# A change to a kernel

A Trainium2 kernel in Tile for eight cores. Each change is traced through the code before it is run; then its result is given, and at the end why.

## The inputs

From the reference program:

~~~python
D_MODEL = 1024
BATCH = 1
SEQ = 2048
DEPTH = 2
N_MIXERS = 2
CONV_K = 4
EPS = 1e-6
M_INNER = 2 * D_MODEL
M_HEADS = 4
M_DV = M_INNER // M_HEADS
M_DK = M_DV // 2
M_CHUNK = 64
R_WIDTH = 3 * D_MODEL // 2
R_BLOCKS = 8
R_BS = R_WIDTH // R_BLOCKS
LRU_C = 8.0
N_A = (DEPTH + 1) // 2
N_B = DEPTH // 2
kernel_name = "hybrid_mlstm_rglru_trunk"
_drawn_inputs = setup_float32
def setup_float32(seed: int = 0) -> dict:
    key = jax.random.key(0)
    ks = iter(jax.random.split(key, 32))
    nrm = lambda shape, scale: jax.random.normal(next(ks), shape, jnp.float32) * scale
    i_w = 3 * M_INNER + 2 * M_HEADS
    lam_u = jax.random.uniform(next(ks), (N_B, R_WIDTH), jnp.float32, 0.9, 0.999)
    sig = lam_u ** (1.0 / LRU_C)
    b_f = jnp.broadcast_to(jnp.linspace(3.0, 6.0, M_HEADS, dtype=jnp.float32), (N_A, M_HEADS))
    return {
        "x": nrm((BATCH, SEQ, D_MODEL), 1.0),
        "ln_g": 1.0 + nrm((DEPTH, D_MODEL), 0.05),
        "final_g": 1.0 + nrm((D_MODEL,), 0.05),
        "m_w_in": nrm((N_A, D_MODEL, i_w), D_MODEL ** -0.5),
        "m_conv_w": nrm((N_A, CONV_K, M_INNER), CONV_K ** -0.5),
        "m_conv_b": nrm((N_A, M_INNER), 0.02),
        "m_w_q": nrm((N_A, M_HEADS, M_DV, M_DK), M_DV ** -0.5),
        "m_w_k": nrm((N_A, M_HEADS, M_DV, M_DK), M_DV ** -0.5),
        "m_w_v": nrm((N_A, M_HEADS, M_DV, M_DV), M_DV ** -0.5),
        "m_b_i": nrm((N_A, M_HEADS), 0.1),
        "m_b_f": b_f + nrm((N_A, M_HEADS), 0.1),
        "m_norm_w": 1.0 + nrm((N_A, M_INNER), 0.05),
        "m_skip": 1.0 + nrm((N_A, M_INNER), 0.05),
        "m_w_out": nrm((N_A, M_INNER, D_MODEL), M_INNER ** -0.5),
        "r_w_in": nrm((N_B, D_MODEL, 2 * R_WIDTH), D_MODEL ** -0.5),
        "r_conv_w": nrm((N_B, CONV_K, R_WIDTH), CONV_K ** -0.5),
        "r_conv_b": nrm((N_B, R_WIDTH), 0.02),
        "r_w_a": nrm((N_B, R_BLOCKS, R_BS, R_BS), R_BS ** -0.5),
        "r_b_a": nrm((N_B, R_WIDTH), 0.02),
        "r_w_x": nrm((N_B, R_BLOCKS, R_BS, R_BS), R_BS ** -0.5),
        "r_b_x": nrm((N_B, R_WIDTH), 0.02),
        "r_lam": jnp.log(sig / (1.0 - sig)),
        "r_w_out": nrm((N_B, R_WIDTH, D_MODEL), R_WIDTH ** -0.5),
    }
def setup_float32(seed=0):
    import zlib
    import numpy as np
    out = dict(_drawn_inputs(seed))
    spreads = {}
    factors = {'m_conv_b': 3.146,
     'm_b_i': 200.0,
     'm_skip': 3.378,
     'r_b_a': 52.608,
     'r_b_x': 23.994,
     'm_norm_w': 3.182}
    for name, (base, spread) in spreads.items():
        noise = np.random.default_rng([zlib.crc32(name.encode()), seed]).standard_normal(out[name].shape)
        drawn = base * np.exp(spread * noise) if base else spread * noise
        out[name] = __import__('jax').numpy.asarray(drawn.astype(out[name].dtype))
    for name, factor in factors.items():
        out[name] = (out[name] * factor).astype(out[name].dtype)
    return out
def setup_inputs():
    return {k: jnp.asarray(v).astype(jnp.bfloat16) for k, v in setup_float32(0).items()}
~~~

## The kernel

This version passes the check below. Parts that the changes do not touch are left out, as marked.

~~~python
import numpy as np
import ml_dtypes
from concourse import mybir
import concourse.bass as bass
from concourse.libnrt import PhysicalAddress, get_dma_mask_from_physical
from concourse.replica_groups import logical_to_physical_core_id
BF = mybir.dt.bfloat16
F32 = mybir.dt.float32
AL = mybir.AluOpType
AF = mybir.ActivationFunctionType
AX = mybir.AxisListType
PSUM = bass.MemoryType.PSUM
GROUPS = [list(range(8))]
EPS = 1e-6
NEG = -1e30
def input_shard_spec():
    return {"x": (None, ("core_a", "core_b", "hbm"), None)}
def kernel(tc, ins, outs):
    nc = tc.nc
    V, S, G, PE, SY = nc.vector, nc.scalar, nc.gpsimd, nc.tensor, nc.sync
    out = outs[0]
    x = ins["x"]
    tblv = np.zeros((8, 128, 137), np.float32)
    for p in range(8):
        tblv[p, :, 0] = 1.0 if p > 0 else 0.0
        tblv[p, :, 1 + p] = 1.0
        tblv[p, p // 2, 9:] = 1.0
# ... lines 28 to 40 left out
    ET = mybir.EngineType
    ORD = {ET.PE, ET.Activation, ET.DVE, ET.Pool}
    ctxs = []
    def pool(name, bufs, space=None):
        p = tc.tile_pool(name=name, bufs=bufs, space=space) if space is not None else tc.tile_pool(name=name, bufs=bufs)
        ctxs.append(p)
        return p.__enter__()
    cp = pool("const", 1)
    wpool = pool("wts", 5)
# ... lines 50 to 54 left out
    def ps(name, cols=512):
        return pmm.tile([128, 512], F32, name=name, tag="mm")
    def xchg(out_ap, in_ap, **kw):
        with tc.collective(replica_groups=GROUPS, shared_outs=[out_ap], sems=1) as cc:
            inc = cc.remote_dma_broadcast_einops(out_ap, in_ap, remote_sem=cc.sems[0], **kw)
            cc.wait_inc(cc.sems[0], inc, acquire=[out_ap])
            return cc.last_trigger
    xt = act.tile([128, 2, 1024], BF, name="xt")
    ident = cp.tile([128, 128], BF, name="ident")
    pr = cp.tile([128, 2, 128], BF, name="pr")
    tbl = cp.tile([128, 137], F32, name="tbl")
    wgt = cp.tile([128, 8, 8], BF, name="wgt")
    wg2 = cp.tile([128, 8, 36], BF, name="wg2")
    bif = cp.tile([4, 2], BF, name="bif")
    cstt = cp.tile([128, 128], F32, name="cstt")
    selt = cp.tile([68, 524], BF, name="selt")
    gbf = cp.tile([128, 1024], BF, name="gbf")
    lg = cp.tile([16, 128], BF, name="lg")
    SY.dma_start(out=xt[:, 0, :], in_=x[0, 0:128, :])
    S.dma_start(out=xt[:, 1, :], in_=x[0, 128:256, :])
    S.dma_start(out=ident[:], in_=id_d[:, :])
    def ploads(eng, col, items):
        r0 = 0
        for a, n in items:
            a = a.rearrange("j (t p) -> (j t) p", p=128) if len(a.shape) == 2 else a.rearrange("(t p) -> t p", p=128)
            eng.dma_start(out=pr[r0:r0 + n, col, :], in_=a)
            r0 += n
    SY.dma_start(out=lg[:], in_=ins["ln_g"].rearrange("j (t p) -> (j t) p", p=128))
# ... lines 83 to 87 left out
    G.dma_start(out=tbl[:], in_=tbl_d[bass.ds(pid, 1), :, :].rearrange("o p f -> p (o f)"))
    def wload(src, shape, nm, split=2, tag=None, eng=None, after=None):
        t = act.tile(shape, BF, name=nm, tag=tag) if tag else wpool.tile(shape, BF, name=nm, tag="w")
        if after is not None:
            V.tensor_copy(t[:, 0::shape[1] // split, 0:1], after.unsqueeze(1).broadcast_to((128, split, 1)))
        n = shape[1] // split
        for i in range(split):
            (eng or SY).dma_start(out=t[:, i * n:(i + 1) * n, :], in_=src[:, i * n:(i + 1) * n, :])
        return t
    win = ins["m_w_in"][0]
    def winchunk(base, j, nm, split=2):
        return wload(win[:, base + j * 512: base + (j + 1) * 512].rearrange("(k p) f -> p k f", p=128), [128, 8, 512], nm, split)
    wo0 = winchunk(4096, 0, "wo", 4)
    wxm = [winchunk(0, 0, "wxm", 4)]
    SY.dma_start(out=selt[:], in_=sel_d[:, :])
    SY.dma_start(out=cstt[:], in_=cst_d[:, :])
    wxm.append(winchunk(0, 1, "wxm", 4))
    wxm.append(winchunk(0, 2, "wxm", 4))
    SY.dma_start(out=gbf[:], in_=ins["final_g"][:].partition_broadcast(128))
    mhalf = cp.tile([128, 4], F32, name="mhalf")
    V.memset(mhalf[:], -0.5)
    ones = cp.tile([128, 4], BF, name="ones")
    V.memset(ones[:], 1.0)
    onesf = cp.tile([4, 256], F32, name="onesf")
    V.memset(onesf[:], 1.0)
    def sumsq(xin, ss, c, n, dve=False):
        if dve:
            V.scalar_tensor_tensor(u1[:, 0, 0:n], xin, 1.0, xin, AL.mult, AL.mult, accum_out=ss[:, c:c + 1])
        else:
            junk = tmp.tile([128, 1024], BF, name="junk", tag="junk", bufs=1)
            S.activation(junk[:, 0:n], xin, AF.Square, accum_out=ss[:, c:c + 1])
    def rfinish(ss, parts):
        if parts == 2:
            V.tensor_tensor(ss[:, 0:1], ss[:, 0:1], ss[:, 3:4], AL.add)
        V.tensor_scalar(ss[:, 1:2], ss[:, 0:1], 1.0 / 1024, EPS, AL.mult, AL.add)
        G.tensor_tensor(ss[:, 2:3], ss[:, 1:2], mhalf[:, 0:1], AL.pow)
        return ss[:, 2:3]
    def transp8(src):
        p = ptr.tile([128, 8, 128], BF, name="ptrt", tag="tr")
        for k in range(8):
            PE.transpose(p[:, k, :], src[:, k * 128:(k + 1) * 128], ident[:])
        return p
    prm = cp.tile([128, 112], F32, name="prm")
    lgT = cp.tile([128, 16], F32, name="lgT")
    def params1():
        p = ptr.tile([128, 8, 128], BF, name="ptrt", tag="tr")
        PE.transpose(p[:, 0, 0:112], pr[0:112, 0, :], ident[0:112, 0:112])
        V.tensor_copy(prm[:], p[:, 0, 0:112])
    p = ptr.tile([128, 8, 128], BF, name="ptrt", tag="tr")
    PE.transpose(p[:, 0, 0:16], lg[:], ident[0:16, 0:16])
    V.tensor_copy(lgT[:], p[:, 0, 0:16])
    def cw(j, t):
        return prm[:, j * 16 + t: 1 + j * 16 + t]
    def gT(l):
        return lgT[:, 8 * l:8 * l + 8].unsqueeze(2).broadcast_to((128, 8, 128))
    uT = act.tile([128, 8, 260], BF, name="uT", tag="U")
    u1 = act.tile([128, 2, 1024], BF, name="u1")
    scs = []
    with tc.manual_schedule(engines={ET.Activation}):
        for t in range(2):
            ss = tmp.tile([128, 4], F32, name="ss", tag="ss", bufs=4)
            sumsq(xt[:, t, :], ss, 0, 1024, dve=t == 0)
            scs.append(rfinish(ss, 1))
        ploads(S, 0, ((ins["m_conv_w"][0], 64), (ins["m_conv_b"][0], 16), (ins["m_norm_w"][0], 16), (ins["m_skip"][0], 16)))
        ploads(S, 1, ((ins["r_conv_w"][0], 48), (ins["r_conv_b"][0], 12), (ins["r_b_a"][0], 12), (ins["r_b_x"][0], 12), (ins["r_lam"][0], 12)))
    for t in range(2):
        V.tensor_scalar(u1[:, t, :], xt[:, t, :], scs[t], None, AL.mult)
        p = transp8(u1[:, t, :])
        for c in range(2):
            ks = slice(4 * c, 4 * c + 4)
            V.tensor_tensor(uT[:, ks, 4 + t * 128: 4 + (t + 1) * 128], p[:, ks, :], gT(0)[:, ks, :], AL.mult)
    h0_s = act.tile([128, 8, 3], BF, name="h0_s")
    h0_r = act.tile([128, 8, 24], BF, name="h0_r")
    V.tensor_copy(h0_s[:], uT[:, :, 257:260])
    xchg(h0_r[:], h0_s[:].rearrange("p a b -> p (a b)"), repeat="R p f -> S p R f")
    o2 = act.tile([128, 2, 2048], BF, name="o2", tag="O")
    oth = {}
    def o_mm(j, w, tt):
        p = ps("po")
        for k in range(8):
            PE.matmul(p[:], lhsT=uT[:, k, 4 + tt * 128: 4 + (tt + 1) * 128], rhs=w[:, k, :], start=k == 0, stop=k == 7)
        return p
    def o_th(j, tt, p):
        th5 = tmp.tile([128, 512], F32, name="th5", tag="th5", bufs=2)
        oth[j, tt] = th5
        S.activation(th5[:], p[:], AF.Tanh, scale=0.5)
    def o_fin(j, tt, p):
        V.tensor_scalar(o2[:, tt, j * 512:(j + 1) * 512], oth[j, tt][:], 1.0, None, AL.add)
    def ochunk(j, w, tts):
        for tt in tts:
            p = ps("po")
            for k in range(8):
                PE.matmul(p[:], lhsT=uT[:, k, 4 + tt * 128: 4 + (tt + 1) * 128], rhs=w[:, k, :], start=k == 0, stop=k == 7)
            th5 = tmp.tile([128, 512], F32, name="th5", tag="th5", bufs=2)
            S.activation(th5[:], p[:], AF.Tanh, scale=0.5)
            V.tensor_scalar(o2[:, tt, j * 512:(j + 1) * 512], th5[:], 1.0, None, AL.add)
    ochunk(0, wo0, [0])
    G.tensor_scalar(uT[:, :, 1:4], h0_r[:, bass.ds((pid + 7) % 8, 1), :].rearrange("p o (a b) -> p (o a) b", a=8), tbl[:, 0:1], None, AL.mult)
    with tc.manual_schedule(engines={ET.Activation, ET.PE}):
        V.tensor_copy(wg2[:, :, 0:4], wgt[:, :, 0:4])
        V.tensor_copy(wg2[:, :, 32:36], wgt[:, :, 4:8])
        pg = psm.tile([128, 512], F32, name="pg", tag="sm")
        for k in range(8):
            PE.matmul(pg[0:36, 0:256], lhsT=wg2[:, k, :], rhs=uT[:, k, 4:260], start=k == 0, stop=k == 7)
        gt = act.tile([4, 10, 260], F32, name="gt", tag="G")
        bff = cp.tile([4, 2], F32, name="bff")
        V.tensor_copy(bff[:], bif[:])
        IR, FP, LF, FC, GG, MM, NM, NMT, WL, EM = (gt[:, i, 0:256] for i in range(10))
        V.tensor_scalar(FP, pg[32:36, 0:256], bff[:, 1:2], None, AL.add)
        S.activation(LF, FP, AF.Abs)
        S.activation(LF, LF, AF.Exp, scale=-1.0)
        S.activation(LF, LF, AF.Ln, bias=1.0)
# ... lines 200 to 204 left out
        sc_s = act.tile([128, 2], F32, name="sc_s")
        sc_r = act.tile([128, 8, 2], F32, name="sc_r")
# ... lines 207 to 211 left out
        prm2 = cp.tile([128, 96], F32, name="prm2")
        p = ptr.tile([128, 8, 128], BF, name="ptrt", tag="tr")
        PE.transpose(p[:, 0, 0:96], pr[0:96, 1, :], ident[0:96, 0:96])
        V.tensor_copy(prm2[:], p[:, 0, 0:96])
        lamt = cp.tile([128, 6, 12], F32, name="lamt")
        hb = cp.tile([128, 24], F32, name="hb")
        V.tensor_scalar(hb[:], prm2[:, 60:84], 0.5, None, AL.mult)
        S.activation(lamt[:, 0, :], prm2[:, 84:96], AF.Abs)
        S.activation(lamt[:, 0, :], lamt[:, 0, :], AF.Exp, scale=-1.0)
    xchg(sc_r[:], sc_s[:], repeat="R p f -> S p R f")
    m_all = act.tile([4, 9], F32, name="m_all")
    V.memset(m_all[:], 0.0)
    sm4 = act.tile([4, 64], F32, name="sm4")
    g3 = act.tile([68, 256], F32, name="g3", tag="PG")
    G.memset(g3[:], 0.0)
    g3b = act.tile([68, 260], BF, name="g3b")
    G.memset(g3b[:], 0.0)
    mid = act.tile([4, 260], BF, name="mid")
    def gsplit():
        hi, r, m = g3b[0:4, 0:257], gt[:, 8, 0:257], mid[:, 0:257]
        V.tensor_copy(hi, gt[:, 6, 0:257])
        V.tensor_tensor(r, gt[:, 6, 0:257], hi, AL.subtract)
        V.tensor_copy(m, r)
        V.tensor_tensor(g3b[64:68, 0:257], r, m, AL.subtract)
        V.tensor_copy(g3b[32:36, 0:257], m)
# ... lines 237 to 250 left out
    def gexps():
        S.activation(sm4[:, 16:24], sm4[:, 8:16], AF.Exp)
        S.activation(g3[32:36, :], GG, AF.Exp, bias=gt[:, 6, 255:256])
        S.activation(g3[64:68, :], NMT, AF.Exp)
    xmb = act.tile([128, 16, 260], BF, name="xmb", tag="A")
    xc = act.tile([128, 16, 256], BF, name="xc", tag="X")
    yc = act.tile([128, 8, 256], F32, name="yc", tag="KK")
    def xmtile(t):
        j, i = t // 4, t % 4
        if j == 3 and i == 0:
            wxm.append(winchunk(0, 3, "wxm"))
        p = ps("pxm")
        for k in range(8):
            PE.matmul(p[:, 0:259], lhsT=wxm[j][:, k, i * 128:(i + 1) * 128], rhs=uT[:, k, 1:260], start=k == 0, stop=k == 7)
        S.activation(xmb[:, t, 1:260], p[:, 0:259], AF.Copy)
        G.tensor_scalar(yc[:, t % 8, :], xmb[:, t, 1:257], cw(0, t), prm[:, 64 + t:65 + t], AL.mult, AL.add)
    def xmtap(t, jj):
        if 0 <= t < 16:
            V.scalar_tensor_tensor(yc[:, t % 8, :], xmb[:, t, 1 + jj:257 + jj], cw(jj, t), yc[:, t % 8, :], AL.mult, AL.add)
    def xmsilu(t):
        S.activation(xc[:, t, :], yc[:, t % 8, :], AF.Silu)
    v = act.tile([128, 2, 2048], BF, name="v", tag="Vv")
    wv = {}
    def vtile(h, tt):
        hp, h2 = h // 2, h % 2
        if hp not in wv:
            wv[hp] = wload(ins["m_w_v"][0, 2 * hp:2 * hp + 2].rearrange("h (k p) f -> p (h k) f", p=128), [128, 8, 512], "wv")
        p = ps("pv")
        for k in range(4):
            PE.matmul(p[:], lhsT=xmb[:, 4 * h + k, 4 + tt * 128: 4 + (tt + 1) * 128], rhs=wv[hp][:, h2 * 4 + k, :], start=k == 0, stop=k == 3)
        S.activation(v[:, tt, h * 512:(h + 1) * 512], p[:], AF.Copy)
    gtk = act.tile([128, 32], F32, name="gtk")
    selp = cp.tile([68, 136], BF, name="selp")
    G.memset(selp[:], 0.0)
    g3r = act.tile([68, 256], F32, name="g3r", tag="CA")
    g3s = act.tile([68, 3, 256], BF, name="g3s", tag="C")
# ... lines 287 to 300 left out
    def ptks():
        ptk = psm.tile([128, 512], F32, name="ptk", tag="sm")
        for st in range(2):
            for b in range(3):
                PE.matmul(ptk[:, st * 12:st * 12 + 12], lhsT=g3s[:, b, st * 128:(st + 1) * 128], rhs=selt[:, 512:524], start=b == 0, stop=b == 2)
        PE.matmul(ptk[:, 24:32], lhsT=selp[:, 0:128], rhs=dsp, start=True, stop=True)
        V.tensor_copy(gtk[:], ptk[:, 0:32])
    def gs(st, h): return gtk[:, st * 12 + h: st * 12 + h + 1]
    def wl(st, h): return gtk[:, st * 12 + 4 + h: st * 12 + 5 + h]
    def em(tt): return gtk[:, tt * 12 + 8: tt * 12 + 12]
    dcol = gtk[:, 24:32]
    diag = act.tile([128, 48, 128], BF, name="diag", tag="DG")
    def dg(c0, c1):
        for c in range(c0, c1):
            G.tensor_scalar(diag[:, c, :], ident[:], prm2[:, c:c + 1], None, AL.mult)
    Wx = act.tile([128, 4096], BF, name="Wx", tag="W")
# ... lines 317 to 319 left out
    minb = act.tile([128, 4], F32, name="minb")
    wxs = {}
    def wexp_mm(h):
        p = psm.tile([128, 512], F32, name="pE", tag="sm")
        PE.matmul(p[:, 0:257], lhsT=selt[:, 128 * h:128 * (h + 1)], rhs=g3b[:, 0:257], start=True, stop=True)
        wxs[h] = p
    def wexp_s(h):
        p = wxs[h]
        V.tensor_copy(minb[:, h:h + 1], p[:, 256:257])
        tw = tmp.tile([128, 256], F32, name="tw", tag="junk", bufs=1)
        for c in range(2):
            V.scalar_tensor_tensor(tw[:, c * 128:(c + 1) * 128], p[:, c * 128:(c + 1) * 128], gs(c, h), cstt[:, 0:128], AL.add, AL.add)
        S.activation(Ab[:, h, :], p[:, 0:256], AF.Exp, bias=minb[:, h:h + 1])
        S.activation(Wt[:, h, 128:256], p[:, 128:256], AF.Exp, bias=gs(0, h))
        S.activation(Wt[:, h, :].rearrange("p (a b) -> p a b", b=128)[:, 0:3:2, :], tw[:].rearrange("p (a b) -> p a b", b=128), AF.Exp)
    with tc.manual_schedule(engines=ORD | {ET.SP}):
        nsil = 0
        def taps(t):
            xmtap(t, 1)
            xmtap(t - 1, 2)
            xmtap(t - 2, 3)
# ... lines 341 to 384 left out
    kk_ = act.tile([128, 2, 2048], BF, name="kk_", tag="KK")
    kT = kk_[:, 0, :].rearrange("p (a b) -> p a b", a=8)
    kw = kk_[:, 1, :].rearrange("p (a b) -> p a b", a=2)
    qq_ = act.tile([128, 2, 2048], BF, name="qq_", tag="QQ")
    qT = qq_[:, 0, :].rearrange("p (a b) -> p a b", a=8)
    qa = qq_[:, 1, :].rearrange("p (a b) -> p a b", a=8)
    cs = act.tile([128, 8, 520], BF, name="cs", tag="B")
    cr = act.tile([128, 8, 520], BF, name="cr", tag="C")
    V.memset(cs[:, :, 512:520], 0.0)
    wk = wload(ins["m_w_k"][0].rearrange("h (k p) f -> p (h k) f", p=128), [128, 16, 256], "wk")
    pn = psm.tile([128, 512], F32, name="pn", tag="sm")
    cse = []
    def kproj(h):
        for e in range(2):
            p = ps("pk")
            for k in range(4):
                PE.matmul(p[:, 0:256], lhsT=wk[:, 4 * h + k, e * 128:(e + 1) * 128], rhs=xc[:, 4 * h + k, :], start=k == 0, stop=k == 3)
            if h == 0:
                V.tensor_copy(kT[:, 2 * h + e, :], p[:, 0:256])
            else:
                S.activation(kT[:, 2 * h + e, :], p[:, 0:256], AF.Copy)
    def ktrans(h):
        p2 = ptr.tile([128, 8, 128], BF, name="ptk2", tag="tr")
        for st in range(2):
            for e in range(2):
                PE.transpose(p2[:, 2 * st + e, :], kT[:, 2 * h + e, st * 128:(st + 1) * 128], ident[:])
        for st in range(2):
            V.tensor_scalar(kw[:, st, h * 256:(h + 1) * 256].rearrange("p (e f) -> p e f", e=2), p2[:, 2 * st:2 * st + 2, :], wl(st, h), None, AL.mult)
    def kstate(h):
        for e in range(2):
# ... lines 415 to 421 left out
            if e == 0:
                V.tensor_copy(cs[:, 2 * h + e, 0:512], p[:])
            else:
                cse.append(S.activation(cs[:, 2 * h + e, 0:512], p[:], AF.Copy))
    kproj(0)
    kproj(1)
# ... lines 428 to 437 left out
    V.tensor_copy(cs[:, :, 512:513], pn[:, 0:8].unsqueeze(2))
    xchg(cr[:], cs[:], rearrange="R P S F -> S P R F")
    with tc.issue_after(cse[3].ins):
        S.activation(lamt[:, 0, :], lamt[:, 0, :], AF.Ln, bias=1.0)
    V.tensor_scalar(lamt[:, 1, :], prm2[:, 84:96], -1.0, 0.0, AL.mult, AL.max)
    V.tensor_tensor(lamt[:, 1, :], lamt[:, 1, :], lamt[:, 0, :], AL.add)
    V.tensor_scalar(lamt[:, 2, :], lamt[:, 1, :], 4.0, None, AL.mult)
    xcs = act.tile([128, 16, 256], BF, name="xcs", tag="XS")
    for t in range(16):
        G.tensor_scalar(xcs[:, t, :], xc[:, t, :], prm[:, 96 + t:97 + t], None, AL.mult)
    wq = wload(ins["m_w_q"][0].rearrange("h (k p) f -> p (h k) f", p=128), [128, 16, 256], "wq")
    for h in range(4):
        for e in range(2):
# ... lines 451 to 453 left out
            if e == 0:
                S.activation(qT[:, 2 * h + e, :], p[:, 0:256], AF.Copy, scale=1.0 / 16)
            else:
                V.tensor_scalar(qT[:, 2 * h + e, :], p[:, 0:256], 1.0 / 16, None, AL.mult)
            V.tensor_tensor(qa[:, 2 * h + e, :], qT[:, 2 * h + e, :], Ab[:, h, :], AL.mult)
# ... lines 459 to 465 left out
    ps_s = act.tile([128, 8, 520], BF, name="ps_s", tag="D")
    Cin = act.tile([128, 8, 520], BF, name="Cin", tag="CA")
    V.memset(ps_s[:, 0, :], 0.0)
    stt = act.tile([128, 2, 520], F32, name="stt")
    V.memset(stt[:, 0, :], 0.0)
    sti = []
    for r in range(7):
        for c in range(2):
            cl = slice(c * 260, c * 260 + 260)
            o_ = stt[:, (r + 1) % 2, cl] if r < 6 else ps_s[:, 7, cl]
            b = V.scalar_tensor_tensor(o_, stt[:, r % 2, cl], dcol[:, r:r + 1], cr[:, r, cl], AL.mult, AL.add)
        sti.append(b)
        if r < 6:
            G.tensor_copy(ps_s[:, r + 1, :], stt[:, (r + 1) % 2, :])
    a2 = xchg(Cin[:], ps_s[:], rearrange="R P S F -> S P R F")
    Az = act.tile([128, 16, 256], BF, name="Az", tag="A")
    Bz = xcs
    szt = act.tile([128, 16, 256], BF, name="szt", tag="KK")
    wz = {}
    def ztile(t):
        j, i = t // 4, t % 4
        if j not in wz:
            wz[j] = winchunk(2048, j, "wz")
        p = ps("pz")
        for k in range(8):
            PE.matmul(p[:, 0:256], lhsT=wz[j][:, k, i * 128:(i + 1) * 128], rhs=uT[:, k, 4:260], start=k == 0, stop=k == 7)
        S.activation(szt[:, t, :], p[:, 0:256], AF.Silu)
        if t < 12:
            zmul(t)
    def zmul(t):
        with tc.issue_after(sti[6].ins):
            V.tensor_scalar(Az[:, t, :], szt[:, t, :], prm[:, 80 + t:81 + t], None, AL.mult)
        with tc.issue_after(a2.ins):
            G.tensor_tensor(Bz[:, t, :], xcs[:, t, :], szt[:, t, :], AL.mult)
    for t in range(12):
        ztile(t)
    wz[3] = winchunk(2048, 3, "wz")
    yT = act.tile([128, 16, 256], BF, name="yT", tag="G")
    x1 = act.tile([128, 2, 1024], F32, name="x1", tag="KK")
    x1b = act.tile([128, 2, 1024], BF, name="x1b")
    u2T = act.tile([128, 8, 256], BF, name="u2T", tag="U")
    hh = act.tile([128, 2, 2048], BF, name="hh", tag="B")
    hn = act.tile([128, 2, 2048], BF, name="hn", tag="D")
    sts = {}
    def num_den(tt):
        sl = slice(tt * 128, (tt + 1) * 128)
        pd = psm.tile([128, 512], F32, name="pd", tag="sm")
        for h in range(4):
            for e in range(2):
                PE.matmul(pd[:, h:h + 1], lhsT=qa[:, 2 * h + e, sl], rhs=Cin[:, 2 * h + e, 512:513], start=e == 0, stop=False)
            PE.matmul(pd[:, h:h + 1], lhsT=SmT[:, h, tt * 128:(tt + 1) * 128], rhs=ones[:, 0:1], start=False, stop=tt == 0)
            if tt == 1:
                PE.matmul(pd[:, h:h + 1], lhsT=SmT[:, h, 256:384], rhs=ones[:, 0:1], start=False, stop=True)
        st4 = tmp.tile([128, 44], F32, name="st4", tag="st4", bufs=2)
        sts[tt] = st4
# ... lines 521 to 524 left out
    def num_sv(tt, h):
        p = psm.tile([128, 512], F32, name="pN", tag="sm") if (tt, h) == (0, 0) else ps("pN")
        pNs[tt, h] = p
        hs_ = slice(h * 512, (h + 1) * 512)
        PE.matmul(p[:], lhsT=SmT[:, h, tt * 128:(tt + 1) * 128], rhs=v[:, 0, hs_], start=True, stop=False)
        if tt == 1:
            PE.matmul(p[:], lhsT=SmT[:, h, 256:384], rhs=v[:, 1, hs_], start=False, stop=False)
    def num_qc(tt, h):
        st4, p = sts[tt], pNs[tt, h]
        sl = slice(tt * 128, (tt + 1) * 128)
        hs_ = slice(h * 512, (h + 1) * 512)
        for e in range(2):
            PE.matmul(p[:], lhsT=qa[:, 2 * h + e, sl], rhs=Cin[:, 2 * h + e, 0:512], start=False, stop=e == 1)
        V.scalar_tensor_tensor(hh[:, tt, hs_], p[:], st4[:, 8 + h:9 + h], o2[:, tt, hs_], AL.mult, AL.mult, accum_out=st4[:, 12 + h:13 + h])
        junk = tmp.tile([128, 1024], BF, name="junk2", tag="junk", bufs=1)
        S.activation(junk[:, 512 * (h % 2):512 * (h % 2) + 512], hh[:, tt, hs_], AF.Square, accum_out=st4[:, 16 + h:17 + h])
    def num_fin(tt, c):
# ... lines 542 to 548 left out
        elif c == 3:
            V.tensor_scalar(st4[:, 32:36], st4[:, 28:32], 0.0, 4 * EPS, AL.max, AL.add)
            G.tensor_tensor(st4[:, 36:40], st4[:, 32:36], mhalf[:], AL.pow)
        else:
            V.scalar_tensor_tensor(st4[:, 40:44], st4[:, 20:24], -1.0, st4[:, 36:40], AL.mult, AL.mult)
    pth = {}
    def gate_hn(tt, h):
        st4 = sts[tt]
        hs_ = slice(h * 512, (h + 1) * 512)
        V.tensor_scalar(hn[:, tt, hs_], hh[:, tt, hs_], st4[:, 36 + h:37 + h], st4[:, 40 + h:41 + h], AL.mult, AL.add)
    def gate_pt(tt, h):
        p2 = ptr.tile([128, 8, 128], BF, name="pth", tag="tr")
        for i in range(4):
            PE.transpose(p2[:, i, :], hn[:, tt, h * 512 + i * 128: h * 512 + (i + 1) * 128], ident[:])
        pth[tt, h] = p2
    def gate_tr(tt, h):
        gate_hn(tt, h)
        gate_pt(tt, h)
    def gate_y(tt, h):
        sl = slice(tt * 128, (tt + 1) * 128)
        V.tensor_tensor(yT[:, 4 * h:4 * h + 4, sl], pth[tt, h][:, 0:4, :], Az[:, 4 * h:4 * h + 4, sl], AL.mult)
    def gate_a(tt, h, eng):
        sl = slice(tt * 128, (tt + 1) * 128)
        eng.tensor_tensor(yT[:, 4 * h:4 * h + 4, sl], yT[:, 4 * h:4 * h + 4, sl], Bz[:, 4 * h:4 * h + 4, sl], AL.add)
    opp, oss = {}, {}
    def op_mm(tt, h):
        if h == 0:
            opp[tt] = [ps("pwo"), ps("pwo")]
            oss[tt] = tmp.tile([128, 4], F32, name="ss", tag="ss", bufs=4)
        for n in range(2):
            p = opp[tt][n]
            ns = slice(n * 512, (n + 1) * 512)
            for k in range(4 * h, 4 * h + 4):
                PE.matmul(p[:], lhsT=yT[:, k, tt * 128:(tt + 1) * 128], rhs=wob[k // 4][:, k % 4, ns], start=k == 0, stop=k == 15)
    def op_fin(tt):
        pp, ss = opp[tt], oss[tt]
        junk = tmp.tile([128, 1024], BF, name="junk", tag="junk", bufs=1)
        for n in range(2):
            ns = slice(n * 512, (n + 1) * 512)
            V.tensor_tensor(x1[:, tt, ns], pp[n][:], xt[:, tt, ns], AL.add)
            S.activation(junk[:, ns], x1[:, tt, ns], AF.Square, accum_out=ss[:, 3 * n:3 * n + 1])
# ... lines 590 to 595 left out
    def op_x1b(tt):
        S.activation(x1b[:, tt, :], x1[:, tt, :], AF.Copy)
    def u2tr(tt):
        p = transp8(u1[:, tt, :])
        for c in range(2):
            ks = slice(4 * c, 4 * c + 4)
            V.tensor_tensor(u2T[:, ks, tt * 128:(tt + 1) * 128], p[:, ks, :], gT(1)[:, ks, :], AL.mult)
    wob = [wload(ins["m_w_out"][0, c * 512:(c + 1) * 512, :].rearrange("(k p) f -> p k f", p=128), [128, 4, 1024], "wout", after=ps_s[:, 7, 0:1] if c in (1, 2) else None) for c in range(4)]
    rwin = ins["r_w_in"][0]
    rwv = rwin.rearrange("(k p) (j f) -> j p k f", p=128, f=512)
    rwov = ins["r_w_out"][0].rearrange("(c k p) f -> c p k f", p=128, k=4)
    rw = [wload(rwv[j], [128, 8, 512], f"rw{j}", tag=(None, "CA", "C")[j], after=ps_s[:, 7, 0:1] if j == 2 else None) for j in range(3)]
    xr = act.tile([128, 12, 260], BF, name="xr", tag="X")
    xc2 = act.tile([128, 12, 256], BF, name="xc2", tag="W")
    aa = act.tile([128, 12, 256], F32, name="aa", tag="G")
    t1 = act.tile([128, 12, 256], BF, name="t1", tag="D")
    igx = act.tile([128, 12, 256], BF, name="igx", tag="A")
    NP = 6
    sth = act.tile([128, 2, 12], F32, name="sth")
    Pth = act.tile([128, 16, 256], BF, name="Pth", tag="XS")
    Pc = Pth[:, 0:NP, :]
    thi = Pth[:, NP:16, :]
    nthi = 16 - NP
    def pscan(t):
        V.tensor_tensor_scan(Pc[:, t, :], aa[:, t, :], aa[:, t, :], 1.0, AL.mult, AL.min)
    def pend(g):
        n = 6 if g == 0 else NP - 6
        V.tensor_copy(ag_s[g][:, 0:n].unsqueeze(2), Pc[:, 6 * g:6 * g + n, 255:256])
    ag_s = [act.tile([128, 12], F32, name=f"ag_s{i}") for i in range(2)]
    ag_r = [act.tile([128, 8, 12], F32, name=f"ag_r{i}") for i in range(2)]
    sg = act.tile([128, 12, 256], BF, name="sg", tag="O")
    pre = act.tile([128, 2, 3, 6, 9], F32, name="pre", tag="PG")
    hin = act.tile([128, 2, 6], F32, name="hin")
    dum = act.tile([128, 1], F32, name="dum")
    rwo = []
    wbd = []
    def build_wbd():
        for gi, nm in enumerate(("r_w_a", "r_w_x")):
            wb = act.tile([128, 4, 3, 384], BF, name=f"wbd{gi}", tag=("QQ", "Vv")[gi])
# ... lines 635 to 642 left out
            S.dma_start(out=wb[:, :, 2, 192:384], in_=src[1, 64:192])
            wbd.append(wb)
    def xrproj(tt, q, pl=None):
        p = psm.tile([128, 512], F32, name="pxr", tag="sm") if pl else ps("pxr")
        for i in range(3):
            t = 3 * q + i
            for k in range(8):
                PE.matmul(p[:, i * 128:(i + 1) * 128], lhsT=rw[t // 4][:, k, (t % 4) * 128:(t % 4 + 1) * 128], rhs=u2T[:, k, tt * 128:(tt + 1) * 128], start=k == 0, stop=k == 7)
        dst = xr[:, 3 * q:3 * q + 3, 4 + tt * 128: 4 + (tt + 1) * 128]
        src = p[:, 0:384].rearrange("p (i f) -> p i f", i=3)
        if tt == 1:
            S.activation(dst, src, AF.Copy)
        else:
            V.tensor_copy(dst, src)
    def halo(g):
        hs_s = act.tile([128, 6, 3], BF, name=f"hs_s{g}")
        hs_r = act.tile([128, 8, 18], BF, name=f"hs_r{g}")
        gs_ = slice(6 * g, 6 * g + 6)
        G.tensor_copy(hs_s[:], xr[:, gs_, 257:260])
        xchg(hs_r[:], hs_s[:].rearrange("p a b -> p (a b)"), repeat="R p f -> S p R f")
        G.tensor_scalar(xr[:, gs_, 1:4], hs_r[:, bass.ds((pid + 7) % 8, 1), :].rearrange("p o (a b) -> p (o a) b", a=6), tbl[:, 0:1], None, AL.mult)
    def xr0(t):
        p = ps("pxr") if t < 4 else psm.tile([128, 512], F32, name="pxr", tag="sm")
        for k in range(8):
            PE.matmul(p[:, 0:128], lhsT=rw[t // 4][:, k, (t % 4) * 128:(t % 4 + 1) * 128], rhs=u2T[:, k, 0:128], start=k == 0, stop=k == 7)
        V.tensor_copy(xr[:, t, 4:132], p[:, 0:128])
    def conv(t):
        p = ps("pcv")
        for jj in range(4):
            PE.matmul(p[:, 0:256], lhsT=diag[:, jj * 12 + t, :], rhs=xr[:, t, 1 + jj:257 + jj], start=jj == 0, stop=jj == 3)
        V.tensor_scalar(xc2[:, t, :], p[:, 0:256], prm2[:, 48 + t:49 + t], None, AL.add)
    def gate(t):
        q, mt = t // 3, t % 3
        kts = ((0, 1), (0, 1, 2), (1, 2))[mt]
        p = ps("pga")
        for gi in range(2):
            for kt in kts:
                PE.matmul(p[:, gi * 256:(gi + 1) * 256], lhsT=wbd[gi][:, q, kt, mt * 128:(mt + 1) * 128], rhs=xc2[:, 3 * q + kt, :], start=kt == kts[0], stop=kt == kts[-1])
        thr = tmp.tile([128, 256], F32, name="thr", tag="th", bufs=3)
        S.activation(thr[:], p[:, 0:256], AF.Tanh, scale=0.5, bias=hb[:, t:t + 1], accum_out=sth[:, 0, t:t + 1] if t >= NP else None)
        S.activation(thi[:, t % nthi, :], p[:, 256:512], AF.Tanh, scale=0.5, bias=hb[:, 12 + t:13 + t])
        G.tensor_scalar(aa[:, t, :], thr[:], 1.0, lamt[:, 2, t:t + 1], AL.add, AL.mult)
    def sths(_):
        V.scalar_tensor_tensor(sth[:, 1, NP:12], sth[:, 0, NP:12], 256.0, lamt[:, 2, NP:12], AL.add, AL.mult)
    def ig(t):
        V.scalar_tensor_tensor(igx[:, t, :], thi[:, t % nthi, :], 1.0, xc2[:, t, :], AL.add, AL.mult)
    def expsq(q):
        qss = (slice(3 * q, 3 * q + 2), slice(3 * q + 2, 3 * q + 3))
        for qs in qss:
            S.activation(t1[:, qs, :], aa[:, qs, :], AF.Tanh, scale=0.5)
        for qs in qss:
            S.activation(aa[:, qs, :], aa[:, qs, :], AF.Exp, scale=-1.0)
    def igxq(q):
        for t in range(3 * q, 3 * q + 3):
            V.scalar_tensor_tensor(igx[:, t, :], aa[:, t, :], 1.0, igx[:, t, :], AL.add, AL.mult)
    def bmul(t, eng):
        eng.tensor_tensor(igx[:, t, :], igx[:, t, :], t1[:, t, :], AL.mult)
    def scan1(t):
        V.tensor_tensor_scan(h1[:, t, :], aa[:, t, :], igx[:, t, :], 0.0, AL.mult, AL.add)
    def hend(g):
        V.tensor_copy(ag_s[g][:, 6:12].unsqueeze(2), h1[:, 6 * g:6 * g + 6, 255:256])
    def carry(g):
        V.tensor_copy(pre[:, g, 0:2, :, 1:9], ag_r[g][:].rearrange("p r (a c) -> p a c r", a=2))
        f = lambda i: pre[:, g, i].rearrange("p a b -> p (a b)")
        V.tensor_tensor_scan(f(2), f(0), f(1), 0.0, AL.mult, AL.add)
        G.tensor_copy(hin[:, g, :].unsqueeze(2), pre[:, g, 2, :, bass.ds(pid, 1)])
    gp = {}
    def gproj(c):
        pl, tg = ((psm, "sm"), (psm, "sm"), (ptr, "tr"), (ptr, "tr"), (pmm, "mm"), (pmm, "mm"))[c]
        p = pl.tile([128, 512], F32, name="pg2", tag=tg)
        gp[c] = p
        for i in range(2):
            t = 2 * c + i
            for k in range(8):
                PE.matmul(p[:, i * 256:(i + 1) * 256], lhsT=rw[3 + t // 4][:, k, (t % 4) * 128:(t % 4 + 1) * 128], rhs=u2T[:, k, :], start=k == 0, stop=k == 7)
    def gsilu(c):
        S.activation(sg[:, 2 * c:2 * c + 2, :], gp[c][:].rearrange("p (a b) -> p a b", a=2), AF.Silu)
    V.memset(dum[:], 1.0)
    with tc.manual_schedule(engines=ORD):
        for h in range(4):
            num_sv(1, h)
        num_den(1)
        for h in range(4):
            num_qc(1, h)
        num_sv(0, 0)
        num_den(0)
        num_fin(1, 0)
        num_qc(0, 0)
        num_fin(1, 1)
        num_sv(0, 1)
        num_fin(1, 2)
        num_fin(1, 3)
        num_qc(0, 1)
        num_sv(0, 2)
        num_qc(0, 2)
        num_sv(0, 3)
        num_fin(1, 4)
        gate_hn(1, 0)
        num_qc(0, 3)
        ztile(12)
        ztile(13)
        gate_pt(1, 0)
        ztile(14)
        gate_tr(1, 1)
        ztile(15)
        gate_y(1, 0)
        num_fin(0, 0)
        gate_tr(1, 2)
        num_fin(0, 1)
        gate_a(1, 0, V)
        num_fin(0, 2)
        gate_y(1, 1)
        num_fin(0, 3)
        op_mm(1, 0)
        zmul(12)
        zmul(13)
        gate_a(1, 1, V)
        zmul(14)
        zmul(15)
        gate_y(1, 2)
        gate_tr(1, 3)
        op_mm(1, 1)
        gate_a(1, 2, V)
        num_fin(0, 4)
        gate_y(1, 3)
        gate_tr(0, 0)
        gate_a(1, 3, V)
        op_mm(1, 2)
        gate_tr(0, 1)
        gate_y(0, 0)
        gate_a(0, 0, G)
        op_mm(1, 3)
        gate_tr(0, 2)
        gate_y(0, 1)
        gate_a(0, 1, G)
        gate_tr(0, 3)
        op_mm(0, 0)
        gate_y(0, 2)
        gate_a(0, 2, V)
        gate_y(0, 3)
        gate_a(0, 3, V)
        op_mm(0, 1)
        op_fin(1)
        op_x1b(1)
        build_wbd()
        G.memset(pre[:], 0.0)
        op_mm(0, 2)
        u2tr(1)
        S.activation(dum[:], dum[:], AF.Exp)
        op_mm(0, 3)
        op_fin(0)
        xrproj(1, 0)
        xrproj(1, 1)
        halo(0)
        xrproj(1, 2, psm)
        u2tr(0)
        xrproj(1, 3, psm)
        op_x1b(0)
        halo(1)
        lastx = xr[:, 11, 259:260]
        xr0(0)
        xr0(1)
        xr0(2)
        xr0(3)
        rw += [wload(rwv[j], [128, 8, 512], f"rw{j}", after=lastx) for j in range(3, 6)]
        rwo.append(wload(rwov[0], [128, 4, 1024], "rwo", after=lastx))
        conv(0)
        conv(1)
        conv(2)
        xr0(4)
        gate(0)
        gate(1)
        gate(2)
        xr0(5)
        xr0(6)
        conv(3)
        conv(4)
        conv(5)
        expsq(0)
        ig(0)
        ig(1)
        ig(2)
        xr0(7)
        pscan(0)
        pscan(1)
        gate(3)
        gate(4)
        gate(5)
        xr0(8)
        conv(6)
        conv(7)
        conv(8)
        pscan(2)
        xr0(9)
        expsq(1)
        ig(3)
        ig(4)
        ig(5)
        pscan(3)
        pscan(4)
        gate(6)
        gate(7)
        gate(8)
        xr0(10)
        xr0(11)
        conv(9)
        conv(10)
        conv(11)
        expsq(2)
        ig(6)
        ig(7)
        ig(8)
        pscan(5)
        gate(9)
        gate(10)
        gate(11)
        igxq(0)
        ig(9)
        ig(10)
        ig(11)
        sths(0)
        igxq(1)
        gproj(0)
        pend(0)
        expsq(3)
        S.activation(ag_s[1][:, NP - 6:6], sth[:, 1, NP:12], AF.Exp, scale=-1.0)
        igxq(2)
        for t in (11,):
            V.scalar_tensor_tensor(igx[:, t, :], aa[:, t, :], 1.0, igx[:, t, :], AL.add, AL.mult)
        for t in (9, 10):
            G.tensor_tensor(thi[:, t % nthi, :], aa[:, t, :], igx[:, t, :], AL.mult)
            G.tensor_tensor(igx[:, t, :], igx[:, t, :], thi[:, t % nthi, :], AL.add)
        for sl_ in (slice(0, 1), slice(1, 3), slice(3, 6), slice(6, 9), slice(9, 12)):
            S.activation(t1[:, sl_, :], t1[:, sl_, :], AF.Sqrt, scale=0.25)
        for c in range(1, 6):
            gproj(c)
        h1 = act.tile([128, 12, 256], BF, name="h1", tag="CA")
        for t in range(12):
            bmul(t, V if t < 2 else G)
        for t in range(12):
            scan1(t)
            if t == 5:
                hend(0)
                xchg(ag_r[0][:], ag_s[0][:], repeat="R p f -> S p R f")
            if t == 10:
                carry(0)
        for c in range(6):
            gsilu(c)
        S.activation(dum[:], dum[:], AF.Sqrt)
        hend(1)
        xchg(ag_r[1][:], ag_s[1][:], repeat="R p f -> S p R f")
    for c in range(1, 3):
        rwo.append(wload(rwov[c], [128, 4, 1024], "rwo"))
    y2 = act.tile([128, 12, 256], BF, name="y2", tag="B")
    fo = act.tile([128, 2, 1024], BF, name="fo", tag="U")
    outv = out[0].rearrange("(r t p) f -> p t r f", p=128, t=2)
    frt = [[act.tile([128, 2, 7, 256], BF, name=f"fr{tt}{n}", tag=("X", "W", "QQ", "Vv")[2 * tt + n]) for n in range(2)] for tt in range(2)]
    frs = [[frt[tt][c // 2][:, c % 2] for c in range(4)] for tt in range(2)]
    flat = [f for fr in frs for f in fr]
    pgt = act.tile([128, 1024], F32, name="pgt", tag="C")
    with tc.collective(replica_groups=GROUPS, shared_outs=flat, sems=8, alternate_barrier_sems=True) as cc:
        def hfull(tt, t):
            sl = slice(tt * 128, (tt + 1) * 128)
            if t >= NP:
                V.tensor_tensor_scan(h1[:, t, sl], aa[:, t, sl], igx[:, t, sl], hin[:, t // 6, t % 6:t % 6 + 1] if tt == 0 else h1[:, t, 127:128], AL.mult, AL.add)
                return
            V.scalar_tensor_tensor(h1[:, t, sl], Pc[:, t, sl], hin[:, t // 6, t % 6:t % 6 + 1], h1[:, t, sl], AL.mult, AL.add)
        def y2m(tt, t, eng=V):
            sl = slice(tt * 128, (tt + 1) * 128)
            eng.tensor_tensor(y2[:, t, sl], h1[:, t, sl], sg[:, t, sl], AL.mult)
        fss, fpp = {}, {}
        def fres(tt):
            pp = [ps("pwo2"), ps("pwo2")]
            ss = tmp.tile([128, 4], F32, name="ss", tag="ss", bufs=4)
            fss[tt], fpp[tt] = ss, pp
            for n in range(2):
                PE.matmul(pp[n][:], lhsT=ident[:], rhs=x1b[:, tt, n * 512:(n + 1) * 512], start=True, stop=False)
        def fproj(tt):
            ss, pp = fss[tt], fpp[tt]
            for ks in [(k,) for k in range(9)] + [(9, 10, 11)]:
                for n in range(2):
                    for k in ks:
                        PE.matmul(pp[n][:], lhsT=y2[:, k, tt * 128:(tt + 1) * 128], rhs=rwo[k // 4][:, k % 4, n * 512:(n + 1) * 512], start=False, stop=k == 11)
            junk = tmp.tile([128, 1024], BF, name="junk", tag="junk", bufs=1)
            S.activation(junk[:, 0:512], pp[0][:], AF.Square, accum_out=ss[:, 0:1])
            S.activation(junk[:, 512:1024], pp[1][:], AF.Square, accum_out=ss[:, 1:2])
        def fnorm(tt):
            ss, pp = fss[tt], fpp[tt]
            V.tensor_scalar(ss[:, 2:3], ss[:, 0:1], 1.0 / 1024, EPS, AL.mult, AL.add)
            if tt == 1:
                V.tensor_tensor(pgt[:, 0:512], pp[0][:], gbf[:, 0:512], AL.mult)
            S.activation(ss[:, 3:4], ss[:, 1:2], AF.Sqrt, scale=1.0 / 1024, bias=ss[:, 2:3])
        def fout(tt):
            ss, pp = fss[tt], fpp[tt]
            V.reciprocal(ss[:, 0:1], ss[:, 3:4])
            for c in range(4):
                n, cs_ = c // 2, slice(c * 256, (c + 1) * 256)
                if tt == 0 or c >= 2:
                    V.scalar_tensor_tensor(fo[:, tt, cs_], pp[n][:, (c % 2) * 256:(c % 2) * 256 + 256], ss[:, 0:1], gbf[:, cs_], AL.mult, AL.mult)
                else:
                    S.activation(fo[:, tt, cs_], pgt[:, cs_], AF.Copy, scale=ss[:, 0:1])
        with tc.manual_schedule(engines=ORD):
            fres(0)
            fres(1)
            for t in range(6):
                if t == 4:
                    carry(1)
                hfull(0, t)
                if t > 0:
                    y2m(0, t - 1)
            y2m(0, 5)
            for t in range(6, 12):
                hfull(0, t)
                if t > 6:
                    y2m(0, t - 1, G if t - 1 in (7, 9) else V)
            hfull(1, 0)
            y2m(0, 11)
            fproj(0)
            for t in range(6):
                if t > 0:
                    hfull(1, t)
                y2m(1, t, G)
            fnorm(0)
            hfull(1, 6)
            hfull(1, 7)
            y2m(1, 6)
            fout(0)
            hfull(1, 8)
            y2m(1, 7)
            for t in range(9, 12):
                hfull(1, t)
                y2m(1, t - 1)
            y2m(1, 11)
            fproj(1)
            fnorm(1)
            fout(1)
        for arm in tc.SwitchCoreId([ET.Pool, ET.SP]):
            rank = arm.logical % 8
            if rank == 0:
                cc.wait_entry_barrier(synchronizes=flat)
                tot = 0
                for r in range(1, 8):
                    src = logical_to_physical_core_id(arm.logical + r, arm.node_id_4)
                    tot += bin(get_dma_mask_from_physical(src, arm.pa.phys)).count("1")
                for c in range(8):
                    cc.wait_inc(cc.sems[c], tot, acquire=[flat[c]])
                for tt in range(2):
                    for c in range(2 - tt):
                        w = 512 * (1 + tt)
                        SY.dma_start(out=outv[:, tt, 0, c * w:(c + 1) * w], in_=fo[:, tt, c * w:(c + 1) * w])
                    for c in range(4):
                        SY.dma_start(out=outv[:, tt, 1:8, c * 256:(c + 1) * 256], in_=frs[tt][c])
            else:
                dst = PhysicalAddress.from_phys(logical_to_physical_core_id(arm.logical - rank, arm.node_id_4), node_id=arm.node_id_4)
                for tt in range(2):
                    for c in range(4):
                        cc.remote_dma(frs[tt][c][:, rank - 1, :], fo[:, tt, c * 256:(c + 1) * 256], remote_sem=cc.sems[4 * tt + c], pid=dst.pnc, routing_id=dst.rid,
                                      dma_engine_mask=get_dma_mask_from_physical(arm.pa.phys, dst.phys))
    for c in reversed(ctxs):
        c.__exit__(None, None, None)
~~~

## The check

Each version is built for the chip and then run in the instruction-level simulator with its race detector on. The run must end, and the outputs must be finite and agree with the reference within bounds. A version can fail by a data race, a semaphore race, a deadlock, NaN or inf, wrong values, a read of memory that it has not written, or a refusal by the build. The simulator fills memory that was never written with NaN and refuses most reads of bytes that still belong to an earlier tile. Tile gives a tile its slot at its first write; tiles of one tag take their slots in the order in which the code first writes them, while other ready work may be reordered; a deadlock over slots is found when the kernel is built.

## Change 1, to the kernel above

~~~diff
--- before.py
+++ after.py
@@ -877,30 +877,7 @@
         for c in range(1, 6):
             gproj(c)
         h1 = act.tile([128, 12, 256], BF, name="h1", tag="CA")
-        for t in range(12):
-            bmul(t, V if t < 2 else G)
-        for t in range(12):
-            scan1(t)
-            if t == 5:
-                hend(0)
-                xchg(ag_r[0][:], ag_s[0][:], repeat="R p f -> S p R f")
-            if t == 10:
-                carry(0)
-        for c in range(6):
-            gsilu(c)
-        S.activation(dum[:], dum[:], AF.Sqrt)
-        hend(1)
-        xchg(ag_r[1][:], ag_s[1][:], repeat="R p f -> S p R f")
-    for c in range(1, 3):
-        rwo.append(wload(rwov[c], [128, 4, 1024], "rwo"))
-    y2 = act.tile([128, 12, 256], BF, name="y2", tag="B")
-    fo = act.tile([128, 2, 1024], BF, name="fo", tag="U")
-    outv = out[0].rearrange("(r t p) f -> p t r f", p=128, t=2)
-    frt = [[act.tile([128, 2, 7, 256], BF, name=f"fr{tt}{n}", tag=("X", "W", "QQ", "Vv")[2 * tt + n]) for n in range(2)] for tt in range(2)]
-    frs = [[frt[tt][c // 2][:, c % 2] for c in range(4)] for tt in range(2)]
-    flat = [f for fr in frs for f in fr]
-    pgt = act.tile([128, 1024], F32, name="pgt", tag="C")
-    with tc.collective(replica_groups=GROUPS, shared_outs=flat, sems=8, alternate_barrier_sems=True) as cc:
+        y2 = act.tile([128, 12, 256], BF, name="y2", tag="B")
         def hfull(tt, t):
             sl = slice(tt * 128, (tt + 1) * 128)
             if t >= NP:
@@ -910,6 +887,33 @@
         def y2m(tt, t, eng=V):
             sl = slice(tt * 128, (tt + 1) * 128)
             eng.tensor_tensor(y2[:, t, sl], h1[:, t, sl], sg[:, t, sl], AL.mult)
+        for t in range(12):
+            bmul(t, V if t < 2 else G)
+        for t in range(11):
+            scan1(t)
+            if t == 5:
+                hend(0)
+                xchg(ag_r[0][:], ag_s[0][:], repeat="R p f -> S p R f")
+            if t == 10:
+                carry(0)
+        for c in range(6):
+            gsilu(c)
+        for t in range(2):
+            hfull(0, t)
+            y2m(0, t)
+        scan1(11)
+        S.activation(dum[:], dum[:], AF.Sqrt)
+        hend(1)
+        xchg(ag_r[1][:], ag_s[1][:], repeat="R p f -> S p R f")
+    for c in range(1, 3):
+        rwo.append(wload(rwov[c], [128, 4, 1024], "rwo"))
+    fo = act.tile([128, 2, 1024], BF, name="fo", tag="U")
+    outv = out[0].rearrange("(r t p) f -> p t r f", p=128, t=2)
+    frt = [[act.tile([128, 2, 7, 256], BF, name=f"fr{tt}{n}", tag=("X", "W", "QQ", "Vv")[2 * tt + n]) for n in range(2)] for tt in range(2)]
+    frs = [[frt[tt][c // 2][:, c % 2] for c in range(4)] for tt in range(2)]
+    flat = [f for fr in frs for f in fr]
+    pgt = act.tile([128, 1024], F32, name="pgt", tag="C")
+    with tc.collective(replica_groups=GROUPS, shared_outs=flat, sems=8, alternate_barrier_sems=True) as cc:
         fss, fpp = {}, {}
         def fres(tt):
             pp = [ps("pwo2"), ps("pwo2")]
@@ -944,11 +948,11 @@
         with tc.manual_schedule(engines=ORD):
             fres(0)
             fres(1)
-            for t in range(6):
-                if t == 4:
+            for t in range(2, 6):
+                if t == 5:
                     carry(1)
                 hfull(0, t)
-                if t > 0:
+                if t > 2:
                     y2m(0, t - 1)
             y2m(0, 5)
             for t in range(6, 12):
~~~

### Trace

1. Hunks, in order.
 - Hunk 1: the `bmul`/`scan1` loops, `gsilu`, the `dum` activation, `hend(1)`, the second exchange, the `rwo` loads and the final collective's opening are removed at this place. `y2` (tag "B", [128, 12, 256] BF) is now declared right after `h1`.
 - Hunk 2: `hfull` and `y2m` are now defined outside the collective. `bmul` is put back, `scan1` runs for t = 0..10, `gsilu` for c = 0..5, then `hfull(0, t)` and `y2m(0, t)` for t = 0, 1, then `scan1(11)`, `dum`, `hend(1)`, the exchange. The loads, `fo`, `frt`, `pgt` and the collective follow.
 - Hunk 3: the tail loop runs over t = 2..5, `carry(1)` moves from t == 4 to t == 5, and the `y2m` guard becomes `t > 2`.

2. Names. Does each moved function find its variables? `hfull` uses `NP`, `h1`, `aa`, `igx`, `hin`, `Pc`. All are bound earlier; `h1` is bound one line above `y2`. `y2m` uses `y2`, `h1`, `sg`, with `sg` bound long before. Nothing in either body names `cc`, `fo` or `flat`, so leaving the collective's body costs no name.

3. Is `hin` written before the early `hfull(0, 0)`? For t = 0 and 1, both below NP = 6, the branch is
 `V.scalar_tensor_tensor(h1[:, t, sl], Pc[:, t, sl], hin[:, t // 6, ...], h1[:, t, sl], AL.mult, AL.add)`,
 which reads `hin[:, 0, 0:1]` and `hin[:, 0, 1:2]`. The writer is `carry(0)`, by `G.tensor_copy(hin[:, g, :].unsqueeze(2), ...)`. It runs at t == 10, still inside `range(11)`. The GpSimd write against the Vector read is a traced tile dependency and gets a wait. `Pc[:, 0]` and `Pc[:, 1]` come from `pscan(0)` and `pscan(1)`, `h1[:, 0]` and `h1[:, 1]` from `scan1(0)` and `scan1(1)`.

4. Do the in-place updates spoil a later read of the raw scan? `hend(0)` reads column 255 of `h1[:, 0:6]` at t == 5, earlier in the code, and the updates write columns 0..127 only. `hend(1)` reads `h1[:, 6:12, 255:256]`; channel tiles 0 and 1 are outside it. `hfull(1, 0)` later corrects columns 128..255 of tile 0 with its own `Pc` columns, untouched so far. For t < 6 no `hfull(1, t)` starts from column 127, so no correction is applied twice.

5. Does `hend(1)` see `scan1(11)`? The order in code is `scan1(11)`, `dum`, `hend(1)`, exchange. Tiles 6..10 were scanned in the loop and 11 just before. All six ends are written. The other half, `ag_s[1][:, NP - 6:6]`, which is columns 0..5, is filled by the Exp of `sth` ahead of this block. The payload of 12 columns is whole.

6. `sg` before `y2m(0, 0)`: `y2m` reads `sg[:, 0, 0:128]` and `sg[:, 1, 0:128]`. `gsilu(0)` writes `sg[:, 0:2, :]`, and the `gsilu` loop stands in front of the new lines. A read placed earlier would have met unwritten bytes or the dead `o2` (tag "O"); here the writer comes first.

7. Slot of `y2`. Its first write is now `y2m(0, 0)` inside the manual block. The visible tag "B" holders are `cs`, `hh`, `y2`, in that order. The last printed reads of `hh` are `gate_hn(0, 3)` and the Squares in `num_qc`. All are earlier in program order; `gate_hn(0, 3)` runs on Vector long before, and the Squares on ScalarE precede `gsilu`. So the wait for the slot points only backwards. The shape is unchanged, so no space is added. Parts of `num_fin` are left out; whatever they read is called before this place too.

8. Could the new Vector waits close a cycle? Vector's order is now `scan1(0..5)`, `hend(0)`, `scan1(6..10)`, the Vector part of `carry(0)`, `hfull(0,0)`, `y2m(0,0)`, `hfull(0,1)`, `y2m(0,1)`, `scan1(11)`, `hend(1)`.
 - `hfull(0,0)` waits on GpSimd's `hin` copy. GpSimd's queue before it has `bmul(2..11)` and the first exchange. `bmul` needs `t1` (ScalarE Sqrt, emitted earlier) and `igx`; the first exchange needs `hend(0)`. None needs `scan1(11)`.
 - `y2m(0,0)` waits on ScalarE `gsilu(0)`, which waits on TensorE `gproj(0)`. The full `gsilu` run needs `gproj(1..5)`, all emitted before `h1`.

9. Do those `gproj` banks need something stuck behind Vector? `gproj` takes "sm", "sm", "tr", "tr", "mm", "mm". Earlier holders are read by `xr0` copies on Vector, `conv` tiles by a Vector `tensor_scalar`, transposed tiles by `u2tr`, and gate tiles by ScalarE Tanh; each stands before `scan1(0)`. Weights `rw[3..5]` are loaded after `lastx`, also earlier. Their slot holders are used by TensorE work that precedes `gproj`. The chain contains no Vector instruction later than the new lines, so it drains.

10. Across cores, every core sends the first exchange at t == 5 and only then waits in `carry(0)`. The second is sent after `hend(1)`, which depends on the first exchange and local work only. `carry(0)` already preceded `hend(1)` on Vector, so no new circular wait between cores appears.

11. The `rwo[1]`, `rwo[2]` loads stay after the block. With five "wts" slots, live holders are `rw0`, `rw3`, `rw4`, `rw5`, `rwo[0]`; `rwo[1]` replaces `rw0` (done after the `xr0` work), `rwo[2]` replaces `rw3` (done after `gproj(1)`). Neither release is tied to the moved Vector work.

12. Tail loop by hand: t = 2 does `hfull(0,2)`; t = 3 `hfull(0,3)`, `y2m(0,2)`; t = 4 `hfull(0,4)`, `y2m(0,3)`; t = 5 `carry(1)`, `hfull(0,5)`, `y2m(0,4)`; then `y2m(0,5)`. With tiles 0 and 1 already done, each of 0..5 is handled exactly once. Does anything need `hin[:, 1]` before t == 5? The first reader is `hfull(0, 6)`, in the following loop, so the later `carry(1)` still precedes it.

13. `fproj(0)` reads `y2[:, k, 0:128]` for all k. Tiles 0 and 1 were written in the earlier block on Vector; TensorE gets a wait on a traced tile. `fres` takes "mm" banks that `gsilu(4)` and `gsilu(5)` have read, as ordered by their release.

14. Operand rules: the early Vector instructions have SBUF operands all starting at partition 0, with a [128, 1] F32 scalar, so no quadrants differ. The same dtypes and arithmetic are kept; rounding is unchanged.

15. Forecast: no fault was found. The riskiest new access is the early read of `hin[:, 0]` and `sg` in `hfull(0, 0)` and `y2m(0, 0)`. It is closed by `if t == 10: carry(0)` inside `range(11)` and by the `gsilu` loop standing ahead of the new lines. The version should pass, the remaining doubt being slot behaviour under lines left out.

Verdict before the run: it passes the check (chance of passing: 91 in 100).

### Result

The version passed the check.

## Why change 1 passed

A near version read memory that it had not written, or went out of bounds:

~~~text
concourse.bass_interp.WorkerFailure: Worker process crashed during simulation: 1 (exit code 1), 2 (exit code 1), 4 (exit code 1), 5 (exit code 1), 6 (exit code 1), 7 (exit code 1), 8 (exit code 1)
Worker 1 raised RuntimeError: Attempt to read data for sbuf tensor sg_1291 (id: 115) accessed memory that's potentially conflicting with
- o2_226 (line 163, id: 33)
(The other workers' errors are in this exception's `raised`, and on stderr.)
~~~

From that version to this one:

~~~diff
--- before.py
+++ after.py
@@ -890,5 +890,5 @@
         for t in range(12):
             bmul(t, V if t < 2 else G)
-        for t in range(12):
+        for t in range(11):
             scan1(t)
             if t == 5:
@@ -897,10 +897,10 @@
             if t == 10:
                 carry(0)
-                hfull(0, 0)
-                hfull(0, 1)
-                y2m(0, 0)
-                y2m(0, 1)
         for c in range(6):
             gsilu(c)
+        for t in range(2):
+            hfull(0, t)
+            y2m(0, t)
+        scan1(11)
         S.activation(dum[:], dum[:], AF.Sqrt)
         hend(1)
~~~

The weakest spot is the early `y2m(0, t)`, which multiplies by `sg[:, t, sl]`. `sg` and `o2` share tag "O", and Tile gives a tile its slot at its first write. The only writer of `sg` is `gsilu`. In this version `for c in range(6): gsilu(c)` stands directly in front of the new `hfull`/`y2m` pair, so `gsilu(0)`, which fills `sg[:, 0:2, :]`, precedes both reads in code, and the traced dependency makes Vector wait for ScalarE.

The near version had `y2m(0, 0)` and `y2m(0, 1)` under `if t == 10`, ahead of that loop. Its message, a read of `sg_1291` conflicting with `o2_226`, fits a read of `sg` before any write, while the bytes still belonged to `o2`; the access is likely `y2m(0, 0)`, though the message does not name the instruction. Moving the calls below `gsilu` is what removes it. In the original kernel the same lines were protected by standing in the final collective, after `gsilu`.

The rule comes from the check's text and the message: most reads must follow, in the code, the tile's own write of the bytes that they read. The other early operand, `hin`, is written by `carry(0)`, still inside the scan loop. `hend(1)` still follows `scan1(11)`.

On a chip. No chip run of this version is shown, and a pass in the simulator leaves that open.

The trace in hindsight. Step 6 decided it: it saw that a read placed earlier "would have met unwritten bytes or the dead `o2`", which is what the near version's message shows. Step 7 touched `num_fin`, and the bank releases of steps 9 and 13 depend on pool sizes that are left out; the pass settles these for the build and the simulator only. Steps 4 and 12, on correcting each channel tile exactly once, are consistent with the outputs agreeing with the reference.

To carry over. When a consumer is hoisted into an earlier block, check for every operand that its writing call stands before the new place in the code, above all for a tile that shares its tag with an older one, such as `sg` with `o2`.
